# Narrower per-level recurrence score products, and extra PE warm-up transposes around the expert routing

A Trainium2 kernel in raw Bass, reviewed for correctness before it was run.

## The reference

~~~python
import jax, jax.numpy as jnp
from jax import lax
import numpy as np
D_MODEL = 1024
BATCH = 1
SEQ = 256
DEPTH = 2
D_PLE = 256
HEAD_DIM = 64
FOX_WIDTH = D_MODEL // 2
FOX_HEADS = FOX_WIDTH // HEAD_DIM
HGRN_WIDTH = D_MODEL // 2
HGRN_HEADS = HGRN_WIDTH // HEAD_DIM
HGRN_KEY_DIM = HEAD_DIM
HGRN_VAL_DIM = HEAD_DIM
D_MIX = FOX_WIDTH + HGRN_WIDTH
IN_SPLIT_SIZES = (FOX_WIDTH, FOX_WIDTH, FOX_WIDTH, FOX_HEADS, HGRN_WIDTH, HGRN_WIDTH, HGRN_WIDTH, HGRN_WIDTH)
D_IN = sum(IN_SPLIT_SIZES)
IN_SPLIT_IDX = tuple(int(v) for v in np.cumsum(IN_SPLIT_SIZES)[:-1])
Q_BLOCK = 128
CHUNK = 64
D_FF = 2816
N_EXPERTS = 8
TOP_K = 2
D_EXPERT = 3584
N_DENSE = (DEPTH + 1) // 2
N_MOE = DEPTH // 2
EPS = 1e-6
kernel_name = "hybrid_fox_hgrn2_moe_ple_trunk"
def rmsnorm(x, gain):
    xf = x.astype(jnp.float32)
    y = xf * lax.rsqrt(jnp.mean(xf * xf, axis=-1, keepdims=True) + EPS)
    return (y * gain.astype(jnp.float32)).astype(x.dtype)
def head_rmsnorm(x, gain, n_heads):
    b, s, w = x.shape
    xh = x.reshape(b, s, n_heads, w // n_heads)
    return rmsnorm(xh, gain.reshape(n_heads, w // n_heads)).reshape(b, s, w)
def forgetting_attention(q, k, v, fgate_logit, fgate_bias):
    b, s, _ = q.shape
    h, dh = FOX_HEADS, HEAD_DIM
    q = q.reshape(b, s, h, dh)
    k = k.reshape(b, s, h, dh)
    v = v.reshape(b, s, h, dh)
    log_f = jax.nn.log_sigmoid(fgate_logit.astype(jnp.float32) + fgate_bias.astype(jnp.float32))
    c = jnp.cumsum(log_f, axis=1).transpose(0, 2, 1)
    nb = s // Q_BLOCK
    q_blocks = q.reshape(b, nb, Q_BLOCK, h, dh).transpose(1, 0, 3, 2, 4)
    c_blocks = c.reshape(b, h, nb, Q_BLOCK).transpose(2, 0, 1, 3)
    starts = jnp.arange(nb, dtype=jnp.int32) * Q_BLOCK
    k_pos = jnp.arange(s, dtype=jnp.int32)
    scale = dh ** -0.5
    def attend_block(args):
        q_blk, c_blk, start = args
        logits = jnp.einsum('bhqd,bkhd->bhqk', q_blk, k, preferred_element_type=jnp.float32) * scale
        logits = logits + c_blk[..., None] - c[:, :, None, :]
        q_pos = start + jnp.arange(Q_BLOCK, dtype=jnp.int32)
        causal = k_pos[None, :] <= q_pos[:, None]
        probs = jax.nn.softmax(jnp.where(causal, logits, -jnp.inf), axis=-1)
        return jnp.einsum('bhqk,bkhd->bqhd', probs.astype(v.dtype), v)
    out = lax.map(attend_block, (q_blocks, c_blocks, starts))
    return out.transpose(1, 0, 2, 3, 4).reshape(b, s, h * dh)
def hgrn2_recurrence(q, f_logit, i_in, lower_bound):
    b, s, _ = q.shape
    h, dk, dv = HGRN_HEADS, HGRN_KEY_DIM, HGRN_VAL_DIM
    f32 = jnp.float32
    lb = lower_bound.astype(f32).reshape(h, dk)
    log_f = jnp.logaddexp(jnp.log(lb), jnp.log1p(-lb) + jax.nn.log_sigmoid(f_logit.astype(f32).reshape(b, s, h, dk)))
    key = -jnp.expm1(log_f)
    nc = s // CHUNK
    def to_chunks(a, d):
        return a.reshape(b, nc, CHUNK, h, d).transpose(1, 0, 3, 2, 4)
    q_c = to_chunks(q.astype(f32), dk)
    k_c = to_chunks(key, dk)
    v_c = to_chunks(i_in.astype(f32), dv)
    b_c = jnp.cumsum(to_chunks(log_f, dk), axis=3)
    causal = jnp.tril(jnp.ones((CHUNK, CHUNK), dtype=bool))[:, :, None]
    def chunk_step(state, inp):
        q_t, k_t, v_t, b_t = inp
        decay = jnp.exp(jnp.where(causal, b_t[:, :, :, None, :] - b_t[:, :, None, :, :], -jnp.inf))
        scores = jnp.einsum('bhtd,bhsd,bhtsd->bhts', q_t, k_t, decay)
        out = jnp.einsum('bhts,bhsv->bhtv', scores, v_t) + jnp.einsum('bhtd,bhdv->bhtv', q_t * jnp.exp(b_t), state)
        b_end = b_t[:, :, -1:, :]
        new_state = jnp.exp(b_end[:, :, 0, :])[..., None] * state + jnp.einsum('bhsd,bhsv->bhdv', k_t * jnp.exp(b_end - b_t), v_t)
        return new_state, out
    state0 = jnp.zeros((b, h, dk, dv), f32)
    _, o = lax.scan(chunk_step, state0, (q_c, k_c, v_c, b_c))
    return o.transpose(1, 0, 3, 2, 4).reshape(b, s, h * dv).astype(q.dtype)
def swiglu(u, w_gate, w_up, w_down):
    return (jax.nn.silu(u @ w_gate) * (u @ w_up)) @ w_down
def moe_swiglu(u, w_router, w_gate, w_up, w_down):
    b, s, d = u.shape
    t = u.reshape(b * s, d)
    logits = jnp.dot(t, w_router, preferred_element_type=jnp.float32)
    top_logit, top_idx = lax.top_k(logits, TOP_K)
    top_w = jax.nn.softmax(top_logit, axis=-1)
    gate = jnp.einsum('tk,tke->te', top_w, jax.nn.one_hot(top_idx, N_EXPERTS, dtype=jnp.float32)).astype(u.dtype)
    out = jnp.zeros_like(t)
    for e in range(N_EXPERTS):
        out = out + gate[:, e:e + 1] * swiglu(t, w_gate[e], w_up[e], w_down[e])
    return out.reshape(b, s, d)
def setup_inputs(seed: int = 0) -> dict:
    key = jax.random.key(seed)
    ks = jax.random.split(key, 21)
    def nrm(k, shape, scale):
        return jax.random.normal(k, shape, jnp.float32) * scale
    def gain(k, shape):
        return 1.0 + nrm(k, shape, 0.02)
    return {
        'x': nrm(ks[0], (BATCH, SEQ, D_MODEL), 1.0),
        'p': nrm(ks[1], (DEPTH, BATCH, SEQ, D_PLE), 1.0),
        'w_in': nrm(ks[2], (DEPTH, D_MODEL, D_IN), D_MODEL ** -0.5),
        'fox_gate_bias': 2.0 + nrm(ks[3], (DEPTH, FOX_HEADS), 0.5),
        'fox_out_gain': gain(ks[4], (DEPTH, FOX_WIDTH)),
        'hgrn_lb_logits': nrm(ks[5], (DEPTH, HGRN_WIDTH), 0.1),
        'hgrn_out_gain': gain(ks[6], (DEPTH, HGRN_WIDTH)),
        'w_out': nrm(ks[7], (DEPTH, D_MIX, D_MODEL), D_MIX ** -0.5),
        'mix_norm_gain': gain(ks[8], (DEPTH, D_MODEL)),
        'ffn_norm_gain': gain(ks[9], (DEPTH, D_MODEL)),
        'ple_norm_gain': gain(ks[10], (DEPTH, D_MODEL)),
        'w_ffn_gate': nrm(ks[11], (N_DENSE, D_MODEL, D_FF), D_MODEL ** -0.5),
        'w_ffn_up': nrm(ks[12], (N_DENSE, D_MODEL, D_FF), D_MODEL ** -0.5),
        'w_ffn_down': nrm(ks[13], (N_DENSE, D_FF, D_MODEL), D_FF ** -0.5),
        'w_router': nrm(ks[14], (N_MOE, D_MODEL, N_EXPERTS), D_MODEL ** -0.5),
        'w_exp_gate': nrm(ks[15], (N_MOE, N_EXPERTS, D_MODEL, D_EXPERT), D_MODEL ** -0.5),
        'w_exp_up': nrm(ks[16], (N_MOE, N_EXPERTS, D_MODEL, D_EXPERT), D_MODEL ** -0.5),
        'w_exp_down': nrm(ks[17], (N_MOE, N_EXPERTS, D_EXPERT, D_MODEL), D_EXPERT ** -0.5),
        'w_ple': nrm(ks[18], (DEPTH, D_PLE, D_MODEL), D_PLE ** -0.5),
        'w_ple_gate': nrm(ks[19], (DEPTH, D_MODEL, D_MODEL), D_MODEL ** -0.5),
        'final_norm_gain': gain(ks[20], (D_MODEL,)),
    }
def reference(x, p, w_in, fox_gate_bias, fox_out_gain, hgrn_lb_logits, hgrn_out_gain, w_out, mix_norm_gain, ffn_norm_gain, ple_norm_gain, w_ffn_gate, w_ffn_up, w_ffn_down, w_router, w_exp_gate, w_exp_up, w_exp_down, w_ple, w_ple_gate, final_norm_gain):
    lb_cum = jnp.cumsum(jax.nn.softmax(hgrn_lb_logits.astype(jnp.float32), axis=0), axis=0)
    lower_bounds = lb_cum - lb_cum[0:1]
    h = x
    for i in range(DEPTH):
        u = rmsnorm(h, mix_norm_gain[i])
        z = u @ w_in[i]
        fq, fk, fv, fg, hq, hf, hi, hg = jnp.split(z, IN_SPLIT_IDX, axis=-1)
        a_out = head_rmsnorm(forgetting_attention(fq, fk, fv, fg, fox_gate_bias[i]), fox_out_gain[i], FOX_HEADS)
        r_out = head_rmsnorm(hgrn2_recurrence(hq, hf, hi, lower_bounds[i]), hgrn_out_gain[i], HGRN_HEADS) * jax.nn.silu(hg)
        h = h + jnp.concatenate([a_out, r_out], axis=-1) @ w_out[i]
        u = rmsnorm(h, ffn_norm_gain[i])
        j = i // 2
        if i % 2 == 0:
            h = h + swiglu(u, w_ffn_gate[j], w_ffn_up[j], w_ffn_down[j])
        else:
            h = h + moe_swiglu(u, w_router[j], w_exp_gate[j], w_exp_up[j], w_exp_down[j])
        u = rmsnorm(h, ple_norm_gain[i])
        h = h + (p[i] @ w_ple[i]) * jax.nn.sigmoid(u @ w_ple_gate[i])
    return rmsnorm(h, final_norm_gain)
_drawn_inputs = setup_inputs
def setup_inputs(seed=0):
    import zlib
    import numpy as np
    out = dict(_drawn_inputs(seed))
    spreads = {}
    factors = {'hgrn_out_gain': 4.846,
     'ple_norm_gain': 40.115,
     'final_norm_gain': 25.621,
     'ffn_norm_gain': 2.877,
     'fox_out_gain': 2.723}
    for name, (base, spread) in spreads.items():
        noise = np.random.default_rng([zlib.crc32(name.encode()), seed]).standard_normal(out[name].shape)
        drawn = base * np.exp(spread * noise) if base else spread * noise
        out[name] = __import__('jax').numpy.asarray(drawn.astype(out[name].dtype))
    for name, factor in factors.items():
        out[name] = (out[name] * factor).astype(out[name].dtype)
    return out
~~~

## The kernel before

This version passed the check below.

Parts that the change does not touch are left out, as marked.

~~~python
from contextlib import ExitStack
import concourse.bass as bass
from concourse import mybir
P = 128
DEPTH = 2
SEQ = 256
TT = SEQ // P
D = 1024
KT = D // P
DPLE = 256
PKT = DPLE // P
HD = 64
NH = 8
W = NH * HD
NP = NH // 2
DIN = 7 * W + NH
DFF = 2816
NE = 8
DEX = 3584
NC = 512
HALF = KT // 2
CHUNK = HALF * NC
RAW = 7
SPLIT = 6
LEAD = 4
FFR = (DFF + NC - 1) // NC
EXR = DEX // NC
OVER = (2 * SEQ) // (P + 1)
FIELDS = 7
ITEMS = NE + OVER
EPS = 1e-6
NEG = -1.0e30
LEVELS = [1, 2, 4, 8, 16, 32, 64]
NL = len(LEVELS) + 1
STEPS = len(LEVELS) + 3
ALU = mybir.AluOpType
ACT = mybir.ActivationFunctionType
F32 = mybir.dt.float32
F32R = mybir.dt.float32r
I32 = mybir.dt.int32
U32 = mybir.dt.uint32
AX = mybir.AxisListType.X
COL = dict(fq=0, fk=W, fv=2 * W, fg=3 * W, hq=3 * W + NH, hf=4 * W + NH, hi=5 * W + NH, hg=6 * W + NH)
IN_ORDER = ["hg", "hf", "hq", "fq", "fk", "hi", "fv"]
OUT_ORDER = [(1, 1), (0, 1), (0, 0), (1, 0)]
IN_TRANSPOSED = ["hf", "fq", "fk", "hq"]
ROW_NORM = lambda k: (k % 3) * DEPTH * KT + (k // 3) * KT
GAINS = DEPTH * KT
ROW_FOX = 3 * DEPTH * KT
ROW_HGRN = ROW_FOX + DEPTH * NP
ROW_LB = ROW_HGRN + DEPTH * NP
EXP_ORDER = [("g", 0, 0), ("g", 0, 1), ("u", 0, 0), ("u", 0, 1)]
# ... lines 53 to 56 left out
EXP_LOADS = len(EXP_ORDER)
# ... lines 58 to 62 left out
    for l in range(DEPTH):
        order += [("in", l, c, hf) for c in IN_ORDER for hf in range(2)]
        order += [("out", l, n, hf) for n, hf in OUT_ORDER]
        if l == 0:
            for r in range(FFR - 1):
                order += [("fg", l, r, hf) for hf in range(2)]
                if r >= 1:
                    order += [("fd", l, r - 1, hf) for hf in range(2)]
                order += [("fu", l, r, hf) for hf in range(2)]
            order += [("fg", l, FFR - 1, 0), ("fu", l, FFR - 1, 0)]
            order += [("fd", l, FFR - 2, hf) for hf in range(2)] + [("fd", l, FFR - 1, 0)]
            order += ple_chunks(l)
    return order
def ple_chunks(l):
    return [("pe", l, 0, 0)] + [("pg", l, n, hf) for n in range(2) for hf in range(2)]
assert ff_halves(FFR - 1) == 1 and all(ff_halves(r) == 2 for r in range(FFR - 1))
QUARTERS = [(0, 0), (0, 1), (1, 0), (1, 1)]
STATIC = static_chunks()
NSTATIC = len(STATIC)
TAIL = ple_chunks(1)
TURN_NORM = [0, 2, 3, 4, 6, 7]
TURN_MIX = [1, 5]
MOE_NORM = 4
def split_before(turn):
    return 4 * turn - (4 if turn > TURN_NORM[MOE_NORM] else 0)
def step_bank(s):
    return 6 if s % 2 == 1 else 4
def decayed_to(s):
    return 1 + 2 * (s - 2)
def done(key):
    return STATIC.index(key) + 1
def trunk(nc, x, p, w_in, fox_gate_bias, fox_out_gain, hgrn_lb_logits, hgrn_out_gain, w_out,
          mix_norm_gain, ffn_norm_gain, ple_norm_gain, w_ffn_gate, w_ffn_up, w_ffn_down, w_router,
          w_exp_gate, w_exp_up, w_exp_down, w_ple, w_ple_gate, final_norm_gain, out):
    ctx = ExitStack()
    with ctx:
        def sb(name, shape, dt=F32):
            return ctx.enter_context(nc.sbuf_tensor(name, shape, dt))
        def sem(name):
            return ctx.enter_context(nc.semaphore(name))
        def sems(name, n):
            return [sem(f"{name}{i}") for i in range(n)]
        raw_at = (nc.sbuf_base + 31) // 32 * 32
        raw = sb("raw", [P, RAW, CHUNK])
        wlo = nc.alloc_sbuf_tensor_at("wlo", [P, RAW, CHUNK], F32R, offset=raw_at)
        whi = sb("whi", [P, SPLIT, CHUNK], F32R)
        h = sb("h", [P, TT, D])
        un = sb("un", [P, TT, D])
        uTh = sb("uTh", [P, KT, SEQ], F32R)
        uTl = sb("uTl", [P, KT, SEQ], F32R)
        hTr_at = (nc.sbuf_base + 31) // 32 * 32
        hTr = sb("hTr", [P, 2, TT * NC], F32R)
        attT = nc.alloc_sbuf_tensor_at("attT", [P, 4, 4, P], F32, offset=hTr_at)
        work_at = (nc.sbuf_base + 31) // 32 * 32
        work = sb("work", [P, 12 * 1024])
        scores = sb("scores", [P, TT, NH, P])
        vec = sb("vec", [P, P])
        rows = sb("rows", [P, P])
        ident = sb("ident", [P, P])
        masks = sb("masks", [P, NL, P])
        causal = sb("causal", [P, P])
        before = sb("before", [P, P])
# ... lines 125 to 158 left out
        cross = region(10240, NH, P)
        keyT = region(7168, NP, SEQ)
        spans, span_at = {}, 8192
        for m in LEVELS[1:]:
            spans[m] = region(span_at, NP * SEQ // m)
            span_at += NP * SEQ // m
# ... lines 165 to 197 left out
        psum = [ctx.enter_context(nc.psum_tensor(f"bank{i}", [P, NC], F32)) for i in range(8)]
# ... lines 199 to 203 left out
        tok = nc.dram_tensor("tok", [SEQ, D], F32).ap()
        ybuf = nc.dram_tensor("ybuf", [2 * SEQ + P, D], F32).ap()
# ... lines 206 to 257 left out
        NN = 3 * DEPTH + 1
# ... lines 259 to 380 left out
        def _(pool):
            nc.gpsimd.memset(rows[:, :], 0.0).then_inc(rows_zeroed, 1)
            nc.gpsimd.memset(eps[:, :], EPS).then_inc(eps_ready, 1)
            nc.gpsimd.memset(ident[:, :], 0.0).then_inc(ident_zeroed, 1)
            pool.wait_ge(ident_zeroed, 1)
            nc.gpsimd.affine_select(out=ident[:, :], in_=ident[:, :], compare_op=ALU.not_equal, fill=1.0,
# ... lines 387 to 394 left out
            nc.gpsimd.memset(ones[:, :], 1.0).then_inc(zeroed, 1)
            nc.gpsimd.memset(scores[:, :, :, :], 0.0).then_inc(zeroed, 1)
            nc.gpsimd.iota(iota[:, :], pattern=[[1, P]], base=0, channel_multiplier=0,
                           allow_small_or_imprecise_dtypes=True).then_inc(consts, 1)
            for t in range(TT):
                nc.gpsimd.iota(row_of[:, t:t + 1], pattern=[[0, 1]], base=2 + 2 * P * t, channel_multiplier=2,
                               allow_small_or_imprecise_dtypes=True).then_inc(rows_known, 1)
            nc.gpsimd.iota(spare, pattern=[[0, 1]], base=2 + 2 * SEQ, channel_multiplier=1,
                           allow_small_or_imprecise_dtypes=True).then_inc(rows_known, 1)
            pool.wait_ge(zeroed, ZEROED)
            nc.gpsimd.affine_select(out=causal[:, :], in_=causal[:, :], compare_op=ALU.is_ge, fill=NEG,
# ... lines 406 to 411 left out
            nc.gpsimd.affine_select(out=pick[:, :, :], in_=pick[:, :, :], compare_op=ALU.not_equal, fill=1.0,
                                    base=-HD, pattern=[[-1, NH], [0, P]], channel_multiplier=1).then_inc(consts, 1)
            nc.gpsimd.affine_select(out=masks[:, NL - 1, :], in_=masks[:, NL - 1, :], compare_op=ALU.not_equal,
                                    fill=1.0, base=0, pattern=[[-1, P]], channel_multiplier=1).then_inc(consts, 1)
            built = 6
            for i, m in enumerate(LEVELS):
                nb = P // (2 * m)
                v = masks[:, i, :].rearrange("p (b u m) -> p b u m", u=2, m=m)[:, :, 1, :]
                nc.gpsimd.affine_select(out=v, in_=v, compare_op=ALU.is_ge, fill=1.0, base=-m,
                                        pattern=[[-2 * m, nb], [0, m]], channel_multiplier=1).then_inc(consts, 1)
                built += 1
                pool.wait_ge(consts, built)
                nc.gpsimd.affine_select(out=v, in_=v, compare_op=ALU.is_ge, fill=0.0, base=0,
                                        pattern=[[-2 * m, nb], [0, m]], channel_multiplier=1).then_inc(consts, 1)
                built += 1
            assert built == CONSTS
# ... lines 428 to 456 left out
        def _(act):
# ... lines 458 to 506 left out
            def head_square(l, j, b, ready, count):
                act.wait_ge(ready, count)
                nc.scalar.activation(sq[:, j % 2, :], bank(b), ACT.Square, scale=HD ** -0.5).then_inc(hsq[l], 1)
            def head_root(l, j):
                c = slice(j * NH, (j + 1) * NH)
# ... lines 512 to 520 left out
            def mixer(l):
                first = STATIC.index(("in", l, "hg", 0))
                def out_of(to, b, func, scale, ready, count):
                    act.wait_ge(ready, count)
                    nc.scalar.activation(to, b, func, scale=scale).then_inc(proj_a[l], 1)
                nc.scalar.preload_act_table(ACT.Silu)
                hi_upto(first + 3)
# ... lines 528 to 531 left out
                for c in range(2):
                    b = bank((3 + c) % 4, 2, SEQ)
                    act.wait_ge(consumed, first + 3 + c)
                    nc.scalar.activation(fT[:, 2 * c:2 * c + 2, :], b, ACT.Sigmoid)
                    nc.scalar.activation(keyT[:, 2 * c:2 * c + 2, :], b, ACT.Sigmoid, scale=-1.0).then_inc(proj_a[l], 1)
                    hi_upto(first + 5 + c)
                nc.scalar.preload_act_table_set("natural_log_exp_and_others")
# ... lines 539 to 556 left out
                for par in range(2):
                    act.wait_ge(lev[l], 2 * (STEPS - 1) + par + 1)
                    nc.scalar.activation(cross[:, par::2, :], bank(step_bank(STEPS - 1) + par, NP, P), ACT.Copy).then_inc(cross_ready[l], 1)
                hi_upto(first + 16)
                out_of(hv[:, 0, :], bank(3), ACT.Copy, 1.0, tile0_in[l], 2)
# ... lines 562 to 584 left out
                if l == 1:
                    act.dma_start(gainrow, ffn_norm_gain[1].rearrange("(a d) -> a d", a=1).to_broadcast([P, D])).then_inc(gainrow_in, 16)
                head_root(l, 2)
                if l == 0:
# ... lines 589 to 715 left out
            nc.scalar.preload_act_table(ACT.Exp)
            act.dma_start(gainrow, ple_norm_gain[1].rearrange("(a d) -> a d", a=1).to_broadcast([P, D])).then_inc(gainrow_in, 16)
            act.dma_start(fgain, final_norm_gain.rearrange("(a d) -> a d", a=1).to_broadcast([P, D])).then_inc(fgain_in, 16)
            act.wait_ge(rdiff, 1)
            nc.scalar.activation(gexp, gdiff, ACT.Exp).then_inc(rexp, 1)
# ... lines 721 to 723 left out
            for q in range(2):
                nc.scalar.activation(ysb[:, q * NC:(q + 1) * NC], ident[:, :].unsqueeze(1).to_broadcast([P, 4, P]), ACT.Copy).then_inc(y_ready, 1)
            act.wait_ge(count_ready, 2)
            n_items = act.value_load(item_expert[0:1, ITEMS:ITEMS + 1], min_val=NE, max_val=ITEMS)
# ... lines 728 to 783 left out
        def _(dve):
            V = nc.vector
# ... lines 786 to 869 left out
            def choose(t):
# ... lines 871 to 878 left out
                link(V.tensor_scalar(oh2[:, c], iota[:, 0:NE], topf[:, t * NE + 1:t * NE + 2], None, ALU.is_equal))
            def add_to_h(t, n, of, ready):
                hv_ = h[:, t, n * NC:(n + 1) * NC]
                V.tensor_tensor(hv_, of, hv_, ALU.add).then_inc(ready, 1)
            def halves(v, m):
                f = v.rearrange("p a b -> p (a b)").rearrange("p (b u m) -> p b u m", u=2, m=m)
# ... lines 885 to 892 left out
            def mixer(l):
# ... lines 894 to 896 left out
                if l == 1:
# ... lines 898 to 900 left out
                    for m in range(NP):
                        V.tensor_scalar(keyT[:, m, :], keyT[:, m, :], oml[:, l, m:m + 1], None, ALU.mult).then_inc(
                            key_ready if m == NP - 1 else dchain, 1)
                        chain[0] += 0 if m == NP - 1 else 1
# ... lines 905 to 915 left out
                lo_upto(first + 6)
                for m in LEVELS[:-1]:
                    pair = spans[m].rearrange("p (b u) -> p b u", u=2)
                    link(V.tensor_tensor(spans[2 * m], pair[:, :, 0], pair[:, :, 1], ALU.mult))
# ... lines 920 to 923 left out
                def unit_max(u):
                    t, par, heads = UNITS[u]
                    dve.wait_ge(logits[l], u + 1)
                    n = NC // len(heads)
                    s3 = bank(SBANK[u], len(heads), n)
                    cm = causal[:, :].unsqueeze(1).to_broadcast([P, len(heads), P])
                    link(V.tensor_tensor(s3[:, :, n - P:n], s3[:, :, n - P:n], cm, ALU.add))
                    c0 = t * NH + heads[0]
                    V.tensor_reduce(nmax[:, c0:c0 + 2 * len(heads) - 1:2], s3, AX, ALU.max, negate=True).then_inc(nmax_ready[l], 1)
                def decay(i):
                    m = LEVELS[i]
                    dve.wait_ge(lev[l], 2 * (i + 3))
                    pair = spans[m].rearrange("p (b u) -> p b u", u=2)
                    nb = NP * SEQ // (2 * m)
                    later, earlier = (pair[:, :, k].unsqueeze(2).to_broadcast([P, nb, m]) for k in (1, 0))
                    (_, kl), (qu, _) = halves(keyT, m), halves(qP, m)
                    V.tensor_tensor(kl, kl, later, ALU.mult).then_inc(x_ready[l], 1)
                    V.tensor_tensor(qu, qu, earlier, ALU.mult).then_inc(x_ready[l], 1)
                def take(s):
                    b = step_bank(s)
                    if s >= 1:
                        dve.wait_ge(lev_d[l], 2 * s)
                    for par in range(2):
                        dve.wait_ge(lev[l], 2 * s + par + 1)
                        if s < 2:
                            mask = masks[:, NL - 1, :].bitcast(U32).unsqueeze(1).to_broadcast([P, NP, P])
                            V.copy_predicated(scores[:, s, par::2, :], mask, bank(b + par, NP, P)).then_inc(lev_d[l], 1)
                        else:
                            m = LEVELS[s - 2]
                            nb = P // (2 * m)
                            mask = masks[:, s - 2, :].rearrange("p (b u m) -> p b u m", u=2, m=m)[:, :, 1, :].bitcast(U32)
                            mask = mask.unsqueeze(1).to_broadcast([P, TT * NP, nb, m])
                            to = scores.rearrange("p t h n -> p (t h) n")[:, par::2, :].rearrange("p a (b u m) -> p a b u m", u=2, m=m)[:, :, :, 1, :]
                            of = bank(b + par)[:, 0:TT * NP * HD].rearrange("p (a b m) -> p a b m", a=TT * NP, m=m)
                            V.copy_predicated(to, mask, of).then_inc(lev_d[l], 1)
                def mean_square(j):
                    c = slice(j * NH, (j + 1) * NH)
                    dve.wait_ge(hsq[l], j + 1)
                    link(V.tensor_reduce(hm[:, c], sq[:, j % 2, :].rearrange("p (h d) -> p h d", d=HD), AX, ALU.add))
                    if j >= 2:
                        r = rsum[:, (j - 2) * NH:(j - 1) * NH]
                        dve.wait_ge(probs_ready[l], NH * (j - 1))
                        link(V.scalar_tensor_tensor(ht[:, c], r, EPS, r, ALU.mult, ALU.mult))
                        V.tensor_tensor(hm[:, c], hm[:, c], ht[:, c], ALU.add).then_inc(hms[l], 1)
                    else:
                        V.tensor_scalar(hm[:, c], hm[:, c], EPS, None, ALU.add).then_inc(hms[l], 1)
                def head_norm(j):
                    half, t = 1 - j // 2, j % 2
                    c = slice(j * NH, (j + 1) * NH)
                    dve.wait_ge(hms[l], j + 1)
                    dve.wait_ge(hry[l], j + 1)
                    refine(hm[:, c], hy[:, c], ht[:, c])
                    v = un[:, t, half * W:(half + 1) * W]
                    vt = v.rearrange("p (h d) -> p h d", h=NH)
                    y = hy[:, c].unsqueeze(2).to_broadcast([P, NH, HD])
                    if half == 0:
                        V.tensor_tensor(vt, bank(FOX_BANK[t], NH, HD), y, ALU.mult).then_inc(mix_ready[l], 1)
                    else:
                        link(V.tensor_tensor(vt, bank(HGRN_BANK[t], NH, HD), y, ALU.mult))
                        V.tensor_tensor(v, v, hgate[:, t, :], ALU.mult).then_inc(mix_ready[l], 1)
                def head_part(j):
                    half, t = 1 - j // 2, j % 2
                    return slice(None), slice(4 * half, 4 * half + 4), slice(t * P, (t + 1) * P)
                def head_gained(j):
                    half, t = 1 - j // 2, j % 2
                    row = (ROW_FOX if half == 0 else ROW_HGRN) + l * NP
                    dve.wait_ge(uT_psum, 4 * TURN_MIX[l] + j + 1)
                    g = vec[:, row:row + 4].unsqueeze(2).to_broadcast([P, 4, P])
                    V.tensor_tensor(uT[head_part(j)], bank((FOX_BANK if half == 0 else HGRN_BANK)[t], 4, P), g, ALU.mult).then_inc(tmp_ready, 1)
                def head_rest(j):
# ... lines 994 to 1242 left out
            def select(i):
                V.tensor_scalar(iitem.unsqueeze(2), items[:, 0:6, bass.ds(i, 1)], 1.0, None, ALU.mult).then_inc(mchain, 1)
                dve.wait_ge(mchain, i * 8)
                choose_slots()
# ... lines 1247 to 1347 left out
        def _(pe):
            T = nc.tensor
# ... lines 1350 to 1352 left out
            def raw(t):
                pe.wait_ge(h_ready[4], 2 * t + 2)
                transposes(t, h)
            def transposes(t, of=un):
                for q in range(2):
                    for c in range(4):
# ... lines 1359 to 1370 left out
            def one_tile(o, w, t, hf, nk):
                wh, wl = w
                s = slice(t * P, (t + 1) * P)
                for k in range(nk):
                    kk = hf * HALF + k
# ... lines 1376 to 1381 left out
            def mixer(l):
# ... lines 1383 to 1393 left out
                def transposed(name, c, between=None):
                    o = bank(begin(), 2, SEQ)
                    wh, wl = arrived(("in", l, name, c))
                    for m in range(2):
                        s = slice(m * P, (m + 1) * P)
                        for k in range(KT):
                            last = product(o[:, m, :], wh[:, k, s], wl[:, k, s], uTh[:, k, :], uTl[:, k, :],
# ... lines 1401 to 1406 left out
                    if t == TT - 1:
                        last.then_inc(consumed, 1)
                    elif hf == 1:
                        last.then_inc(tile0_in[l], 1)
                def forget(c0, n):
                    pe.wait_ge(wfg_in[l], 32)
                    for k in range(KT):
                        last = T.matmul(bank(2)[:, c0:c0 + n], wfg[:, k, :], uT[:, k, c0:c0 + n], start=k == 0, stop=k == KT - 1)
                    if c0 + n == SEQ:
                        last.then_inc(fgp, 1)
                def step(s):
                    b0 = step_bank(s)
                    if s == 0:
                        pe.wait_ge(proj_a[l], 6)
                        if l == 1:
                            pe.wait_ge(key_ready, 1)
                    elif s >= 2:
                        pe.wait_ge(x_ready[l], decayed_to(s))
                        pe.wait_ge(lev_d[l], 2 * (s - 1))
                    if 2 <= s < STEPS - 1:
                        m = LEVELS[s - 2]
                        for t in range(TT):
                            for hp in range(NP):
                                for par in range(2):
                                    b = bank(b0 + par, TT * NP, HD)
                                    r = slice(par * HD, (par + 1) * HD)
                                    later = qP[r, hp, t * P:(t + 1) * P].rearrange("p (b u m) -> p b u m", u=2, m=m)[:, :, 1, :]
                                    last = T.matmul(b[:, t * NP + hp, :], keyT[r, hp, t * P:(t + 1) * P], later, start=True, stop=True)
                                    if t == TT - 1 and hp == NP - 1:
                                        last.then_inc(lev[l], 1)
                        return
                    right, ts_, tt_ = (hqT, s, s) if s < 2 else (qP, 0, 1)
                    for hp in range(NP):
                        for par in range(2):
                            b = bank(b0 + par, NP, P)
                            r = slice(par * HD, (par + 1) * HD)
                            last = T.matmul(b[:, hp, :], keyT[r, hp, ts_ * P:(ts_ + 1) * P],
                                            right[r, hp, tt_ * P:(tt_ + 1) * P], start=True, stop=True)
                            if hp == NP - 1:
                                last.then_inc(lev[l], 1)
                def pair_logits(i):
                    if i == 0:
                        pe.wait_ge(consts, CONSTS)
                        pe.wait_ge(negc_ready[l], 1)
                        pe.wait_ge(proj_a[l], 10)
                        pe.wait_ge(lev_d[l], 2 * (STEPS - 1))
                    if i == 1:
                        pe.wait_ge(cross_ready[l], 2)
                        pe.wait_ge(negl_ready, l + 1)
                    if i == 2:
                        pe.wait_ge(pT_ready[l], 2)
                    u0 = 2 * i
                    t, _, some = UNITS[u0]
                    n = NC // len(some)
                    for j in range(len(some)):
                        both = []
                        for u in (u0, u0 + 1):
                            both.append((bank(SBANK[u])[:, j * n:(j + 1) * n], slice(UNITS[u][1] * HD, (UNITS[u][1] + 1) * HD), UNITS[u][2][j]))
                        for o, r, hd in both:
                            T.matmul(o, qT[r, hd // 2, t * P:(t + 1) * P], kT[r, hd // 2, 0:n], start=True, stop=False)
                        for o, r, hd in both:
                            if t == 0:
                                last = T.matmul(o, pickr[r, hd, :].bitcast(F32), negc[r, 0:n], start=False, stop=True)
                            else:
                                T.matmul(o, pickr[r, hd, :], negr[r, 0, 0:n], start=False, stop=False)
                                last = T.matmul(o, pickr[r, hd, :], negr[r, 1, 0:n], start=False, stop=True)
                            if j == len(some) - 1:
                                last.then_inc(logits[l], 1)
                def pair_turn(i):
                    for u in (2 * i, 2 * i + 1):
                        pe.wait_ge(probs_ready[l], sum(len(UNITS[k][2]) for k in range(u + 1)))
                        for c in range(4):
                            last = T.transpose(bank(SBANK[u], 4, P)[:, c, :], probs[u % 2][:, c * P:(c + 1) * P], ident[:, :])
                        last.then_inc(pT_psum[l], 1)
                def attend(t):
# ... lines 1482 to 1484 left out
                    for u in ((0, 1) if t == 0 else (2, 3, 4, 5)):
                        for i, hd in enumerate(UNITS[u][2]):
                            for kt in range(nk):
                                last = T.matmul(bank(FOX_BANK[t])[:, hd * HD:(hd + 1) * HD], probsT[u][:, i * nk + kt, :],
                                                fv[:, kt, hd * HD:(hd + 1) * HD], start=kt == 0, stop=kt == nk - 1)
                    last.then_inc(fox_o[l], 1)
                def recur(t):
# ... lines 1492 to 1495 left out
                    for hd in range(NH):
                        o = bank(HGRN_BANK[t])[:, hd * HD:(hd + 1) * HD]
                        if t == 1:
                            T.matmul(o, cross[:, hd, :], hv[:, 0, hd * HD:(hd + 1) * HD], start=True, stop=False)
                        last = T.matmul(o, scores[:, t, hd, :], hv[:, t, hd * HD:(hd + 1) * HD], start=t == 0, stop=True)
                    last.then_inc(hgrn_o[l], 1)
                def head_turn(j):
                    half, t = 1 - j // 2, j % 2
                    pe.wait_ge(mix_ready[l], j + 1)
                    for c in range(4):
                        k = 4 * half + c
                        last = T.transpose(bank((FOX_BANK if half == 0 else HGRN_BANK)[t], 4, P)[:, c, :],
                                           un[:, t, k * P:(k + 1) * P], ident[:, :])
                    last.then_inc(uT_psum, 1)
                def out_part(n, hf, t):
# ... lines 1511 to 1521 left out
                def first_tiles(b):
# ... lines 1523 to 1546 left out
                    pe.wait_ge(vec_in, 16 * 5)
                    T.transpose(bank(2)[:, 0:P], rows[:, :], ident[:, :]).then_inc(vec_T, 1)
                    pe.wait_ge(lo_ready, 2)
                    some(0, 1, uTh, wl1, stop=True).then_inc(tile0_in[l], 1)
                    some(1, 1, uTh, wl1)
                    pe.wait_ge(uT_ready, 3)
                    some(1, 0, uTl, wh0).then_inc(consumed, 1)
                    pe.wait_ge(uT_ready, 4)
                    some(1, 1, uTl, wh1, stop=True).then_inc(consumed, 1)
                turn = TURN_NORM[3 * l]
                if l == 1:
# ... lines 1558 to 1660 left out
            pe.wait_ge(gain_in, 16)
            T.transpose(bank(0)[:, 0:GAINS], rows[0:GAINS, :], ident[0:GAINS, 0:GAINS]).then_inc(vec_T, 1)
            norm(0, 0)
            mixer(0)
# ... lines 1665 to 1667 left out
            def turn_hidden(r):
                for t in range(TT):
                    pe.wait_ge(ffh_ready, 2 * r + t + 1)
                    for c in range(2 * ff_halves(r)):
                        last = T.transpose(bank(2 + t, 4, P)[:, c, :], ffh[t][:, c * P:(c + 1) * P], ident[:, :])
                    last.then_inc(ffT_ps, 1)
            def down_part(w, t, cc, c, of, start, stop):
                wh, wl = w
                for n in range(2):
                    s = slice(n * NC, (n + 1) * NC)
                    last = product(bank(4 + 2 * t + n), of[0][:, t, cc, :], of[1][:, t, cc, :], wh[:, c, s], wl[:, c, s],
                                   start=start, stop=stop)
                return last
# ... lines 1681 to 1705 left out
            L = FFR - 1
# ... lines 1707 to 1712 left out
            pe.wait_ge(ffT_ready, 2 * (L - 1) + 2)
            both_tiles([bank(2 + t)[:, 0:NC // 2] for t in range(TT)], arrived(("fu", 0, L, 0)), 0, KT)
            for t in range(TT):
                for hf in range(2):
                    w = arrived(("fd", 0, L - 1, hf))
                    for c in range(2):
                        last = down_part(w, t, 2 * hf + c, c, ffT, False, False)
                    if t == 1:
                        last.then_inc(consumed, 1)
                    if t == 0 and hf == 0:
                        turn_hidden(L)
                if t == 1:
                    norm(2, 0)
                pe.wait_ge(ffT_ready, 2 * L + t + 1)
                w = arrived(("fd", 0, L, 0))
                for c in range(2):
                    last = down_part(w, t, c, c, lastT, False, c == 1)
                if t == 0:
                    last.then_inc(first_down, 1)
                    turn_p(0)
            last.then_inc(consumed, 1)
            PLE0 = ple_chunks(0)
            pe.wait_ge(pT_rd[0], 1)
            for t in range(TT):
                embed(0, arrived(PLE0[0]), t)
            gated(0, lambda k: arrived(PLE0[k]), lambda: norm(3, 0))
            mixer(1)
            def warm(n):
                for _ in range(n):
                    T.transpose(bank(2)[:, 0:P], ident[:, :], ident[:, :])
            pe.wait_ge(small_in, 48)
            def scores_of(t):
                for k in range(KT):
                    if t == 1 and k == 0:
                        pe.wait_ge(turned_q0, 1)
                    elif t == 0 and k == 0:
                        pe.wait_ge(tmp_ready, 4 * TURN_NORM[MOE_NORM] + 2)
                    elif t == 1 and k == HALF:
                        pe.wait_ge(tmp_ready, 4 * TURN_NORM[MOE_NORM] + 3)
                    last = T.matmul(bank(t)[:, 0:NE], uT[:, k, t * P:(t + 1) * P], wr[:, k, :], start=k == 0, stop=k == KT - 1)
                last.then_inc(rlog, 1)
            scores_of(0)
            raw(1)
            warm(4)
            scores_of(1)
            one = ones[:, 0:P]
            s0, s1 = selected[:, 0:NE], selected[:, NE:2 * NE]
            pe.wait_ge(sel_count, 1)
            T.matmul(bank(RANKS)[:, 0:NE], before[:, :], s0, start=True, stop=True)
            T.matmul(bank(RANKS)[:, NE:2 * NE], one, s0, start=True, stop=False)
            T.matmul(bank(COUNTS)[:, 0:NE], one, s0, start=True, stop=False)
            turn_p(1)
            pe.wait_ge(sel_count, 2)
            T.matmul(bank(RANKS)[:, NE:2 * NE], before[:, :], s1, start=False, stop=True).then_inc(ranks, 1)
            T.matmul(bank(COUNTS)[:, 0:NE], one, s1, start=False, stop=True).then_inc(ranks, 1)
            def rows_of_item(i, b, s):
                pe.wait_ge(sel_ready, i * 2 + 2)
                for t in range(TT):
                    last = T.matmul(bank(b)[:, 0:2], s[:, t, :], iitem[:, 2 + t:5 + t:2], start=t == 0, stop=t == TT - 1)
                last.then_inc(row_ps, 1)
            def turn_tokens(i):
                pe.wait_ge(xg_in, i * 16)
                for q in range(2):
                    for c in range(4):
                        k = 4 * q + c
                        last = T.transpose(bank(TOKENS[q], 4, P)[:, c, :], xg[:, k * P:(k + 1) * P], ident[:, :])
                    last.then_inc(xT_ps, 1)
            def first_tokens(part, q, banks, done_):
                for c in range(4):
                    for t in range(TT):
                        last = T.matmul(bank(banks[q], 4, P)[:, c, :], half_rows[part][t][:, 4 * q + c, :], first_sel[:, t, :], start=t == 0, stop=t == TT - 1)
                last.then_inc(done_, 1)
            pe.wait_ge(sel_ready, 2)
            pe.wait_ge(rows_hi, 2)
            first_tokens(0, 0, TOKENS, xT_ps)
            first_tokens(0, 1, TOKENS, xT_ps)
            pe.wait_ge(rows_lo, 2)
            first_tokens(1, 0, FIRST_LOW, low_ps)
            pe.wait_ge(count_ready, 2)
            n_items = pe.value_load(item_expert[0:1, ITEMS:ITEMS + 1], min_val=NE, max_val=ITEMS)
            pe.wait_ge(rows_lo, 3)
            first_tokens(1, 1, FIRST_LOW, low_ps)
            pe.wait_ge(pT_rd[1], 1)
            pe.wait_ge(first_rows, 1)
            rows_of_item(0, RANKS_ROW, first_sel.bitcast(F32))
            with pe.Fori(0, n_items) as i:
                def chunk_in(n, k):
                    pe.wait_ge(lo_ready, i * EXP_LOADS + (NSTATIC + n + 1))
                    return parts(NSTATIC + n, k)
                def turn(r):
                    pe.wait_ge(exh_ready, i * EXR + (r + 1))
                    for c in range(4):
                        last = T.transpose(bank(4, 4, P)[:, c, :], exh[r % 2][:, c * P:(c + 1) * P], ident[:, :])
                    last.then_inc(exT_ps, 1)
                for n, (kind, r, hf) in enumerate(EXP_ORDER):
                    if n < 2:
                        pe.wait_ge(euh_ready, i * 2 + (n + 1))
                        pe.wait_ge(eul_ready, i * 2 + (n + 1))
                    if kind == "d":
                        if hf == 0:
# ... lines 1813 to 1817 left out
                        for c, q in [(c, q) for c in range(2) for q in range(2)]:
                            cc = 2 * hf + c
                            s = slice(q * NC, (q + 1) * NC)
                            last = product(bank(5 + q), exhT[r % 2][0][:, cc, :], exhT[r % 2][1][:, cc, :], wh[:, c, s], wl[:, c, s],
                                           start=r == 0 and cc == 0, stop=end and c == 1)
# ... lines 1823 to 1845 left out
            for t in range(TT):
                for q in range(2):
                    if t == 0:
                        pe.wait_ge(y_ready, n_items * 2 + (1 + q))
                    T.matmul(bank(LAST_BANK[t][q]), slot_of[:, t, :], ysb[:, q * NC:(q + 1) * NC], start=True, stop=True).then_inc(last_y, 1)
            embed(1, tail_in(0), 0)
            norm(5, 0)
# ... lines 1853 to 1864 left out
UNITS = [(0, 0, [0, 2, 4, 6]), (0, 1, [1, 3, 5, 7]),
         (1, 0, [0, 2]), (1, 1, [1, 3]), (1, 0, [4, 6]), (1, 1, [5, 7])]
SBANK = [4, 5, 6, 7, 4, 5]
FOX_BANK = [6, 7]
HGRN_BANK = [3, 0]
P_BANK = [0, 2]
RANKS = 5
RANKS_ROW = 5
COUNTS = 4
FIRST_LOW = [6, 1]
PUT_AT = 6
GATES_AT = 9
OVER_AT = 14
LAST_UP = EXP_ORDER.index(("u", EXR - 1, 1))
SELECT_AT = LAST_UP - 12
TOKENS = [7, 3]
LAST_GATE = [7, 4]
LAST_PARTS = [(NC, NC // 2), (NC + NC // 2, NC // 2)]
LAST_BANK = [[4, 5], [7, 6]]
ZEROED = 6
CONSTS = 6 + 2 * len(LEVELS)
_INS = ['x', 'p', 'w_in', 'fox_gate_bias', 'fox_out_gain', 'hgrn_lb_logits', 'hgrn_out_gain', 'w_out',
        'mix_norm_gain', 'ffn_norm_gain', 'ple_norm_gain', 'w_ffn_gate', 'w_ffn_up', 'w_ffn_down', 'w_router',
        'w_exp_gate', 'w_exp_up', 'w_exp_down', 'w_ple', 'w_ple_gate', 'final_norm_gain']
_OUTS = [((1, SEQ, D), 'float32')]
def kernel(**inputs):
# ... lines 1891 to 1896 left out
    for name in _INS:
        a = _np.ascontiguousarray(inputs[name])
        arrays[f"in_{name}_dram"] = a
        args.append(nc.dram_tensor(f"in_{name}_dram", a.shape, _mybir.dt.from_np(a.dtype), kind="ExternalInput").ap())
    for i, (shape, dtype) in enumerate(_OUTS):
        dt = _mybir.dt.from_np(_np.dtype(dtype))
        args.append(nc.dram_tensor(f"out_{i}_dram", shape, dt, kind="ExternalOutput").ap())
# ... lines 1904 to 1908 left out
~~~

## The change

In the level steps of the HGRN2 scores, keys in the last `m` rows of a tile never fall in the earlier half of a `2m` block. The matmul output and the predicated copy therefore shrink to the first `P - m` partitions. Separately, the tensor engine gets idle transposes while it waits for the routing counts and for the first item's selection, so that its clock stays up. These go to bank 0, because `turn_p(1)` has filled bank 2 by then.

~~~diff
--- before.py
+++ after.py
@@ -86,8 +86,10 @@
 def split_before(turn):
     return 4 * turn - (4 if turn > TURN_NORM[MOE_NORM] else 0)
 def step_bank(s):
     return 6 if s % 2 == 1 else 4
+def early_keys(s):
+    return P - LEVELS[s - 2]
 def decayed_to(s):
     return 1 + 2 * (s - 2)
 def done(key):
     return STATIC.index(key) + 1
@@ -950,12 +952,13 @@
                             V.copy_predicated(scores[:, s, par::2, :], mask, bank(b + par, NP, P)).then_inc(lev_d[l], 1)
                         else:
                             m = LEVELS[s - 2]
                             nb = P // (2 * m)
-                            mask = masks[:, s - 2, :].rearrange("p (b u m) -> p b u m", u=2, m=m)[:, :, 1, :].bitcast(U32)
-                            mask = mask.unsqueeze(1).to_broadcast([P, TT * NP, nb, m])
-                            to = scores.rearrange("p t h n -> p (t h) n")[:, par::2, :].rearrange("p a (b u m) -> p a b u m", u=2, m=m)[:, :, :, 1, :]
-                            of = bank(b + par)[:, 0:TT * NP * HD].rearrange("p (a b m) -> p a b m", a=TT * NP, m=m)
+                            keys = slice(0, early_keys(s))
+                            mask = masks[keys, s - 2, :].rearrange("p (b u m) -> p b u m", u=2, m=m)[:, :, 1, :].bitcast(U32)
+                            mask = mask.unsqueeze(1).to_broadcast([early_keys(s), TT * NP, nb, m])
+                            to = scores[keys].rearrange("p t h n -> p (t h) n")[:, par::2, :].rearrange("p a (b u m) -> p a b u m", u=2, m=m)[:, :, :, 1, :]
+                            of = bank(b + par)[keys, 0:TT * NP * HD].rearrange("p (a b m) -> p a b m", a=TT * NP, m=m)
                             V.copy_predicated(to, mask, of).then_inc(lev_d[l], 1)
                 def mean_square(j):
                     c = slice(j * NH, (j + 1) * NH)
                     dve.wait_ge(hsq[l], j + 1)
@@ -1430,9 +1433,9 @@
                                 for par in range(2):
                                     b = bank(b0 + par, TT * NP, HD)
                                     r = slice(par * HD, (par + 1) * HD)
                                     later = qP[r, hp, t * P:(t + 1) * P].rearrange("p (b u m) -> p b u m", u=2, m=m)[:, :, 1, :]
-                                    last = T.matmul(b[:, t * NP + hp, :], keyT[r, hp, t * P:(t + 1) * P], later, start=True, stop=True)
+                                    last = T.matmul(b[0:early_keys(s), t * NP + hp, :], keyT[r, hp, t * P:t * P + early_keys(s)], later, start=True, stop=True)
                                     if t == TT - 1 and hp == NP - 1:
                                         last.then_inc(lev[l], 1)
                         return
                     right, ts_, tt_ = (hqT, s, s) if s < 2 else (qP, 0, 1)
@@ -1736,11 +1739,11 @@
             for t in range(TT):
                 embed(0, arrived(PLE0[0]), t)
             gated(0, lambda k: arrived(PLE0[k]), lambda: norm(3, 0))
             mixer(1)
-            def warm(n):
+            def warm(n, b=2):
                 for _ in range(n):
-                    T.transpose(bank(2)[:, 0:P], ident[:, :], ident[:, :])
+                    T.transpose(bank(b)[:, 0:P], ident[:, :], ident[:, :])
             pe.wait_ge(small_in, 48)
             def scores_of(t):
                 for k in range(KT):
                     if t == 1 and k == 0:
@@ -1761,8 +1764,9 @@
             T.matmul(bank(RANKS)[:, 0:NE], before[:, :], s0, start=True, stop=True)
             T.matmul(bank(RANKS)[:, NE:2 * NE], one, s0, start=True, stop=False)
             T.matmul(bank(COUNTS)[:, 0:NE], one, s0, start=True, stop=False)
             turn_p(1)
+            warm(12, 0)
             pe.wait_ge(sel_count, 2)
             T.matmul(bank(RANKS)[:, NE:2 * NE], before[:, :], s1, start=False, stop=True).then_inc(ranks, 1)
             T.matmul(bank(COUNTS)[:, 0:NE], one, s1, start=False, stop=True).then_inc(ranks, 1)
             def rows_of_item(i, b, s):
@@ -1781,8 +1785,9 @@
                 for c in range(4):
                     for t in range(TT):
                         last = T.matmul(bank(banks[q], 4, P)[:, c, :], half_rows[part][t][:, 4 * q + c, :], first_sel[:, t, :], start=t == 0, stop=t == TT - 1)
                 last.then_inc(done_, 1)
+            warm(8, 0)
             pe.wait_ge(sel_ready, 2)
             pe.wait_ge(rows_hi, 2)
             first_tokens(0, 0, TOKENS, xT_ps)
             first_tokens(0, 1, TOKENS, xT_ps)
~~~

## The check

The check is the build for the chip, then a run in the instruction-level simulator with its race detector on. The run must end, and the outputs must be finite and agree with the reference within bounds. The ways it can end:

A. it passes
B. a data race: two accesses to the same memory (SBUF, PSUM or DRAM) that nothing orders, a PSUM bank conflict among them
C. a semaphore race: a wait that different increments can meet, or an increment or clear that is not ordered with a wait and can change what the wait sees
D. deadlock or hang: instructions wait on each other for ever, whether the build finds the cycle, the simulator stops, or the run times out
E. NaN or inf turns up in an output or on the way
F. wrong values: finite, but they differ from the reference by more than the check allows
G. a read of memory that was never written or still holds another tile's data, or an access out of bounds
H. the build refuses the kernel: no space, an operand or instruction that the hardware rules do not allow, or a check of the builder such as low-precision accumulation
I. the chip stops the program with an error

## The review, before the run

**Dropped key rows.** The level mask is built by two `affine_select` calls.
- The first, with `base=-m`, fills 1.0 where `p < 2mb + m`.
- The second clears `p < 2mb`, so a one stands only where `2mb <= p < 2mb + m`.
- The largest such `p` is at `b = nb - 1`, which gives `P - m - 1`.
- `early_keys(s) = P - LEVELS[s - 2]` is 127, 126, 124, 120, 112, 96, 64 for s = 2..8. These prefixes end exactly at the last row that can hold a one.

At its own level, the dropped rows of `scores` were never written under a true predicate. They keep what they held before, so the values are unchanged in both layers.

**Shapes.** In `take`, the operands `to`, `mask` and `of` all start at partition 0 and span `early_keys(s)` partitions, with free dims `[8, nb, m]`. The bank slice `0:TT * NP * HD` is 512 columns, one full bank. In `step`, the stationary operand `keyT[r, hp, t * P:t * P + early_keys(s)]` has as many columns as `b[0:early_keys(s), ...]` has partitions. `scores[keys]` is a partial index of a 4-D tensor followed by a rearrange, which is ordinary use.

**PSUM reads.** `take(s)` reads only partitions that `step(s)` has just written, and all 512 columns of them. The next users of banks 4 to 7 are the cross step and `pair_logits`. Both start with `start=True` on all 128 partitions, so no reader depends on the rows no longer written.

**PE tiles.** K is 64 at row 0 or 64. M from 96 to 127 needs the full column width, and M = 64 uses a 64-column tile at column 0. The two parities still write different banks (`b0 + par`), so concurrent row tiles do not meet in one bank. `keyT` comes from `region` with no dtype given, apparently plain fp32, so the odd M = 127 should meet no packed-dtype rule.

**Semaphore counts.** `lev` still rises by 2 per step, and `lev_d` by 2 per `take`. `step(s)` waits for `2 * (s - 1)`, which means `take(s - 2)` has released the same bank pair. `decay(i)` still waits for `2 * (i + 3)`. No increment moved.

**`warm(12, 0)`.** Bank 0 last held the router logits of tile 0, from `scores_of(0)`. PE has already passed `pe.wait_ge(sel_count, 1)`. The visible tail of `choose` is `link`ed and builds `oh2` from `topf`. The selection therefore follows every read of those logits by data dependence. Tile 1's logits are in bank 1 and are not touched.

**Open accumulations.** The groups open across the warm-up are RANKS in bank 5 and COUNTS in bank 4. By the Trainium skill's PSUM page, a start clears written bits only in its own bank. Transposes into bank 0 therefore leave both sums intact.

**`warm(8, 0)`.** This runs after the ranks and counts matmuls. What follows before the loop uses banks 7, 3, 6, 1 and 5 (`TOKENS`, `FIRST_LOW`, `RANKS_ROW`). Any later use of bank 0 by PE follows in PE program order. The warm-up data is finite and never read.

**Least trusted place.** `turn_p` is not shown, and `P_BANK = [0, 2]`. If it were indexed by tile, bank 0 would hold half of the turned `p`, and `warm(12, 0)` would overwrite it before it is read. Three things favour indexing by layer:
- The four 128-column blocks of `p` fill exactly one bank.
- Each layer has a single wait `pT_rd[l] >= 1`.
- Bank 0 held logits when layer 1's choice was made, which explains bank 2 there.

The banks of `transposes` are also hidden. However, `scores_of(1)` waits on `turned_q0` and `tmp_ready` for tile 1 before any of the new warm-ups.

**Numerics.** Nothing that is read has changed its arithmetic.

Chances: A 0.84, B 0.07, C 0.01, D 0.01, E 0.01, F 0.02, G 0.01, H 0.02, I 0.01.

Forecast: A

## The result

The version passed the check. It also gave the right result on a Trainium2 chip.

## An earlier try

An earlier version of this change failed with a data race:

~~~text
PsumBankConflict: PSUM bank conflict (core 0): Activation READ(bank2) and the earlier PE WRITE(bank2) both use PSUM bank 2, partitions 0-31, and nothing orders them: the earlier instruction is PE instruction #2929 and engine Activation is only synchronized with PE instructions through #2917. Two engines may not access one 2048-byte PSUM bank within the same 32-partition quadrant at the same time, reads included and whether or not their bytes overlap (here partitions 0-127 on PE and 0-127 on Activation): the bank is one single-ported RAM per partition and the hardware does not arbitrate. On trn2 the NEFF runs to completion and NRT reports TRAINIUM_NC_ERROR_TYPE_PSUM_COLLISION (NRT_EXEC_COMPLETED_WITH_ERR, code 1004), a colliding read can return corrupted data and a colliding Activation or DVE write is mostly dropped; measured for every pairing of a PE write, an Activation read or write and a DVE read or write in one block, clean across quadrants and across banks. Order the two with a semaphore wait, or put them on different banks. (neuron-cc's scheduler fences such pairs, in a pass concourse does not run; Tile serializes the accesses to each PSUM bank.)
[cut]
~~~

From that version to this one:

~~~diff
--- before.py
+++ after.py
@@ -1734,21 +1734,21 @@
                     last.then_inc(first_down, 1)
                     turn_p(0)
             last.then_inc(consumed, 1)
             PLE0 = ple_chunks(0)
             pe.wait_ge(pT_rd[0], 1)
             for t in range(TT):
                 embed(0, arrived(PLE0[0]), t)
             gated(0, lambda k: arrived(PLE0[k]), lambda: norm(3, 0))
             mixer(1)
-            def warm(n):
+            def warm(n, b=2):
                 for _ in range(n):
-                    T.transpose(bank(2)[:, 0:P], ident[:, :], ident[:, :])
+                    T.transpose(bank(b)[:, 0:P], ident[:, :], ident[:, :])
             pe.wait_ge(small_in, 48)
             def scores_of(t):
                 for k in range(KT):
                     if t == 1 and k == 0:
                         pe.wait_ge(turned_q0, 1)
                     elif t == 0 and k == 0:
                         pe.wait_ge(tmp_ready, 4 * TURN_NORM[MOE_NORM] + 2)
                     elif t == 1 and k == HALF:
                         pe.wait_ge(tmp_ready, 4 * TURN_NORM[MOE_NORM] + 3)
@@ -1759,19 +1759,19 @@
             warm(4)
             scores_of(1)
             one = ones[:, 0:P]
             s0, s1 = selected[:, 0:NE], selected[:, NE:2 * NE]
             pe.wait_ge(sel_count, 1)
             T.matmul(bank(RANKS)[:, 0:NE], before[:, :], s0, start=True, stop=True)
             T.matmul(bank(RANKS)[:, NE:2 * NE], one, s0, start=True, stop=False)
             T.matmul(bank(COUNTS)[:, 0:NE], one, s0, start=True, stop=False)
             turn_p(1)
-            warm(12)
+            warm(12, 0)
             pe.wait_ge(sel_count, 2)
             T.matmul(bank(RANKS)[:, NE:2 * NE], before[:, :], s1, start=False, stop=True).then_inc(ranks, 1)
             T.matmul(bank(COUNTS)[:, 0:NE], one, s1, start=False, stop=True).then_inc(ranks, 1)
             def rows_of_item(i, b, s):
                 pe.wait_ge(sel_ready, i * 2 + 2)
                 for t in range(TT):
                     last = T.matmul(bank(b)[:, 0:2], s[:, t, :], iitem[:, 2 + t:5 + t:2], start=t == 0, stop=t == TT - 1)
                 last.then_inc(row_ps, 1)
             def turn_tokens(i):
@@ -1780,19 +1780,19 @@
                     for c in range(4):
                         k = 4 * q + c
                         last = T.transpose(bank(TOKENS[q], 4, P)[:, c, :], xg[:, k * P:(k + 1) * P], ident[:, :])
                     last.then_inc(xT_ps, 1)
             def first_tokens(part, q, banks, done_):
                 for c in range(4):
                     for t in range(TT):
                         last = T.matmul(bank(banks[q], 4, P)[:, c, :], half_rows[part][t][:, 4 * q + c, :], first_sel[:, t, :], start=t == 0, stop=t == TT - 1)
                 last.then_inc(done_, 1)
-            warm(8)
+            warm(8, 0)
             pe.wait_ge(sel_ready, 2)
             pe.wait_ge(rows_hi, 2)
             first_tokens(0, 0, TOKENS, xT_ps)
             first_tokens(0, 1, TOKENS, xT_ps)
             pe.wait_ge(rows_lo, 2)
             first_tokens(1, 0, FIRST_LOW, low_ps)
             pe.wait_ge(count_ready, 2)
             n_items = pe.value_load(item_expert[0:1, ITEMS:ITEMS + 1], min_val=NE, max_val=ITEMS)
             pe.wait_ge(rows_lo, 3)
~~~

## Which parts matter

Each of these was run through the same check:

- the change without its part at lines 954 to 957 (from `mask = masks[:, s - 2, :].rearrange("p (b u m) -> p b u m", u=2, m=m)[`) of the kernel before: passed the check
- the change without its part at lines 1434 to 1434 (from `last = T.matmul(b[:, t * NP + hp, :], keyT[r, hp, t * P:(t + 1) * P], `) of the kernel before: passed the check

## Why

The change has two independent areas. The narrowed score levels could have failed by value or by stale reads. The warm-up transposes could have failed by touching a bank another engine still uses.

**Narrowed rows.** The masks decide this. The first `affine_select` with `base=-m` fills 1.0 where `p < 2mb + m`, and the second clears `p < 2mb`. A one therefore stands only at `2mb <= p < 2mb + m`. The largest such row is `P - m - 1`, so `return P - LEVELS[s - 2]` keeps every live row and drops only rows whose predicate is false everywhere. `scores` keeps in those rows what it held before. A bound even one row smaller, `P - m - 1`, would have left the last live row out and given wrong values (not run).

**Producer and consumer widths.** Two runs with a part left out show that neither half needs the other.
- With the old full-height copy, the narrowed matmul still passed. Each level bank had been filled on all 128 partitions and 512 columns by step 0 (banks 4 and 5) or step 1 (banks 6 and 7). The extra rows read are older written data under a false predicate.
- With the old full-height matmul, the narrowed copy still passed. It simply reads fewer rows.

Every level matmul has `start=True, stop=True`, so nothing accumulates onto the untouched rows. Each step still gives two `lev` increments, and each `take` two of `lev_d`. The wait `pe.wait_ge(lev_d[l], 2 * (s - 1))` still means that `take(s - 2)` has left the bank pair.

**Warm-up bank.** The earlier try decides this. It used `warm(12)` and `warm(8)`, which wrote bank 2, and failed with "Activation READ(bank2)" against an earlier PE write that nothing ordered. The only difference from that version to this one is the bank. In code order `turn_p(1)` comes just before the first new warm-up, and `P_BANK = [0, 2]`. The tool says that Activation was synchronized with PE only through #2917, and the write was #2929. The gap of 12 fits the 12 transposes of `warm(12)` issued after an increment in `turn_p(1)`, if each is one instruction. `warm` increments nothing, so a reader released by an increment in `turn_p(1)` does not wait for it.

Bank 0 is free at that point. Its last shown content is the tile 0 router logits from `scores_of(0)`. PE passes `pe.wait_ge(sel_count, 1)` before the first new warm-up. The shown PE work between the second new warm-up and the loop uses banks 7, 3, 6, 1 and 5, so none of it needs bank 0.

**Open sums.** The groups in `RANKS` (bank 5) and `COUNTS` (bank 4) stay open across `warm(12, 0)` and end with `start=False`. The Trainium skill's PSUM page says that a starting write clears written bits only in its own bank. Warm-ups in bank 4 or 5 would have lost the tile 0 part of the counts or of the ranks without an error on the chip (not run).

**Not settled.** The body of `turn_p`, the full body of `choose` and the reader in the activation stream are left out. The bank map by layer, and the point where `sel_count` rises after the last logit read, are inferred from the earlier try, this version's pass and the shown lines. No run isolates `warm(12, 0)` from `warm(8, 0)`, and which of them raced in the earlier try is read from the order and the gap of 12.

## On a chip

This version also gave the right result on a Trainium2 chip, so correctness there has been observed, though the number of runs is not given. Neither result shows that the warm-ups save time: the Trainium skill's TensorE page says that transpose mode does not count as PE-busy in the same way and does not engage the full clock. Nothing shown measures the speed.

## The review in hindsight

The forecast was right. The step that decided the narrowed levels was working out the mask's largest live row, "which gives `P - m - 1`", and matching it to `early_keys(s)` for every level. Both runs with a part left out agree with it.

For the warm-ups, the review named `turn_p` and `P_BANK` as the least trusted place and gave three reasons to read the index as the layer. The earlier try supports that reading: bank 2 was the one with an activation read in flight. The review also checked the open sums in banks 4 and 5, which a plain search for races between engines would miss.

One argument is thinner than it sounds. "The selection therefore follows every read of those logits by data dependence" rests on the visible tail of `choose`; a later second read of the logits would not be excluded by it. The run with the race detector on reported no such unordered read, and the hidden lines could not be checked by reading.

## What to carry to other kernels

When dummy tensor-engine work is added to fill a wait, treat each write as a real PSUM write: list what the bank last held, who still reads it, and which wait already passed covers that read. A helper's default bank can be safe at one call and a conflict at another, as bank 2 was after `turn_p(1)`. Also keep such work out of any bank with an open accumulation group. When a masked copy is narrowed, derive the last row where the mask can be one and compare it with the new bound for every level.
